# A change to a kernel

A Trainium2 kernel in raw Bass. Each change is traced through the code before it is run; then its result is given, and at the end why.

## The inputs

From the reference program:

~~~python
D_MODEL = 1024
BATCH = 1
SEQ = 1024
DEPTH = 1
CONV_WIDTH = D_MODEL
CONV_K = 3
N_Q_HEADS = 16
N_KV_HEADS = 4
HEAD_DIM = 64
ATTN_WIDTH = N_Q_HEADS * HEAD_DIM
KV_WIDTH = N_KV_HEADS * HEAD_DIM
WINDOW = 128
BLOCK = 128
N_BRANCHES = 2
EPS = 1e-6
NEG_INF = -1e30
IN_SIZES = (CONV_WIDTH, CONV_WIDTH, CONV_WIDTH, CONV_WIDTH,
            ATTN_WIDTH, KV_WIDTH, KV_WIDTH, ATTN_WIDTH,
            N_BRANCHES * D_MODEL)
IN_COLS = sum(IN_SIZES)
SPLIT_POINTS = tuple(int(c) for c in np.cumsum(IN_SIZES)[:-1])
N_MEM = 256
MIX_WIDTH = D_MODEL
POOL_WIDTH = MIX_WIDTH // 2
POOL_GROUPS = 4
POOL_GROUP_DIM = POOL_WIDTH // POOL_GROUPS
POOL_WINDOWS = (2, 4, 8, 16)
GLA_VALUE_WIDTH = MIX_WIDTH - POOL_WIDTH
GLA_KEY_WIDTH = GLA_VALUE_WIDTH // 2
GLA_HEADS = 4
GLA_DK = GLA_KEY_WIDTH // GLA_HEADS
GLA_DV = GLA_VALUE_WIDTH // GLA_HEADS
GLA_GATE_RANK = 16
GLA_GATE_NORMALIZER = 16.0
GLA_CHUNK = 64
OFF_Q = POOL_WIDTH
OFF_K = OFF_Q + GLA_KEY_WIDTH
XATTN_HEADS = 4
def setup_inputs(seed=0):
    out = dict(first_inputs(seed))
    for name, value in second_inputs(seed + 1).items():
        if name != "x":
            out[name + "_2"] = value
    return out
def setup_inputs(seed=0):
    import zlib
    import numpy as np
    out = dict(_drawn_inputs(seed))
    spreads = {}
    factors = {'q_norm_g': 8.0,
     'k_norm_g': 8.0,
     'sinks': 25.643,
     'gate_b': 8.0,
     'gk_b_2': 3.309,
     'gla_norm_w_2': 3.01,
     'norm_xattn_w_2': 8.0,
     'norm_mem_w_2': 7.201,
     'ffn_conv_b_2': 46.766,
     'norm_ffn_w_2': 8.0}
    for name, (base, spread) in spreads.items():
        noise = np.random.default_rng([zlib.crc32(name.encode()), seed]).standard_normal(out[name].shape)
        drawn = base * np.exp(spread * noise) if base else spread * noise
        out[name] = __import__('jax').numpy.asarray(drawn.astype(out[name].dtype))
    for name, factor in factors.items():
        out[name] = (out[name] * factor).astype(out[name].dtype)
    return out
~~~

## The kernel

This version passes the check below. Parts that the changes do not touch are left out, as marked.

~~~python
from contextlib import ExitStack
from itertools import accumulate
import concourse.bass as bass
from concourse import mybir
F32 = mybir.dt.float32
F32R = mybir.dt.float32r
U32 = mybir.dt.uint32
ALU = mybir.AluOpType
ACT = mybir.ActivationFunctionType
AX_X = mybir.AxisListType.X
P = 128
D = 1024
S = 1024
KT = D // P
HALF = 512
# ... lines 16 to 19 left out
HEADS, KV, DH = 16, 4, 64
MEM = 256
POOL_WINDOWS = (2, 4, 8, 16)
CHUNK = 64
XHEADS, XD = 4, 256
FF = 2816
FF_TILES = FF // P
# ... lines 27 to 44 left out
T_X = T_F + FILLERS
C_PLAIN = 2
# ... lines 47 to 54 stand in the diff
T_V = T_QK + 4
T_R = T_V + 4
# ... lines 57 to 69 left out
T_FF = T_XO + 8
PLAIN = 3
T_DN = T_FF + 2 * PLAIN
T_LAST = T_DN + 16
FORM_PAIRS = FF_TILES - PLAIN
WEIGHT_ORDER = ("a11", "s1", "a12", "s2", "s3", "a22", "s4")
# ... lines 76 to 84 left out
FFW = ROWS0
# ... lines 86 to 96 left out
    def link(self, ins):
        self.add(ins)
        self.eng.wait_ge(self.sem, self.value())
# ... lines 100 to 106 left out
def hybrid_then_mixer_kernel(nc, x, norm_g, w_in, conv_w, q_norm_g, k_norm_g, sinks, w_conv_out, w_attn_out,
# ... lines 108 to 112 left out
    with ctx:
        def sem(name):
            return ctx.enter_context(nc.semaphore(name))
        BIG = KT * S * 4
# ... lines 117 to 120 left out
        A, B, C, DD, E = (base0 + n * BIG for n in range(5))
        WRING = base0 + 5 * BIG
        def at(name, shape, dtype, offset):
            size = 4
            for n in shape[1:]:
                size *= n
            assert offset + size <= end0, (name, offset + size - end0)
            return nc.alloc_sbuf_tensor_at(name, shape, dtype, offset=offset)
        wbytes = KT * P * 4
        wraw = [at(f"wraw{n}", [P, KT, P], F32, WRING + n * wbytes) for n in range(2)]
        whi = [at(f"whi{n}", [P, KT, P], F32R, WRING + (2 + n) * wbytes) for n in range(2)]
        wlo = [at(f"wlo{n}", [P, KT, P], F32R, WRING + (4 + n) * wbytes) for n in range(2)]
# ... lines 133 to 140 left out
        R = keep("R", [P, S], F32)
# ... lines 142 to 149 left out
        hgb = keep("hgb", [P, 16], F32)
# ... lines 151 to 169 left out
        TMP = top[0]
# ... lines 171 to 204 left out
        C0, C1 = T_X % 2, 1 - T_X % 2
        CHK = KT // 2
# ... lines 207 to 220 left out
        cu2 = at("conv_u", [P, 2, S + 2], F32, TMP)
        cvb = at("c_form_v", [P, HALF], F32, late - 1536)
        tv = at("conv_result", [P, S], F32, E + 28672)
        zg = at("o_gate", [P, S], F32, TMP + 8224)
# ... lines 225 to 239 stand in the diff
        qk32 = at("qk32", [P, 4, S], F32, A)
        gv32 = at("gv32", [P, 4, S], F32, A + BIG // 2)
        r32 = at("r32", [P, 4, S], F32, B)
        pool32 = at("pool32", [P, 4, S], F32, B + BIG // 2)
# ... lines 244 to 287 left out
        HK = KT // 2
# ... lines 289 to 321 left out
        bank = [ctx.enter_context(nc.psum_tensor(f"bank{n}", [P, 2, HALF], F32)) for n in range(4)]
        def fill_bank(m):
            return (m - 2 * FILLERS) % 3
        def ps(n):
            return bank[n // 2][:, n % 2, :]
# ... lines 327 to 331 left out
        s_w = [sem(f"weights_loaded{n}") for n in range(2)]
        s_whi = sem("weights_hi")
        s_wlo = sem("weights_lo")
        s_acc = sem("acc_ready")
        s_free = sem("acc_free")
# ... lines 337 to 343 left out
        s_back = sem("x_back")
# ... lines 345 to 388 left out
        s_gt = sem("gate_tanh")
        s_conv_stored = sem("conv_stored")
        s_conv_back = [sem(f"conv_and_others_back{n}") for n in range(8)]
        s_chi = sem("conv_hi")
        s_clo = sem("conv_lo")
        s_mg = sem("merged_ready")
        s_mhi = sem("merged_hi")
        s_mlo = sem("merged_lo")
# ... lines 397 to 449 left out
        s_braw = sem("form_sums")
        s_bu = sem("form_terms")
        s_as = sem("weight_sums")
        s_ahi = sem("weight_forms_hi")
        s_alo = sem("weight_forms_lo")
        s_m = sem("form_products")
        s_cp = sem("form_copies")
        s_c = sem("form_results")
# ... lines 458 to 475 left out
        spill = nc.dram_tensor("x_spill", [P, KT * S], F32).ap()
        spill_v = spill.rearrange("p (k s) -> p k s", k=KT)
        conv_spill = nc.dram_tensor("conv_spill", [P, KT * S], F32).ap().rearrange("p (k s) -> p k s", k=KT)
        SPILLED = FILLERS + 2 * len(EXTRA_PAIRS)
        spilled_at = {c: n for n, c in enumerate(FILL_TILES + [c for pair in EXTRA_PAIRS for c in pair])}
        fill_spill = nc.dram_tensor("filler_spill", [P, SPILLED * S], F32).ap()\
            .rearrange("p (t s) -> p t s", t=SPILLED)
        o_spill = nc.dram_tensor("o_spill", [D, S], F32).ap()
        o_parts = o_spill.rearrange("(g d n) s -> g d n s", g=2, d=DH)
        FILLED, XR, OB, ZB, OS = s_conv_back[0:4], *s_conv_back[4:8]
        RING = 16 * FILLERS // 4
# ... lines 487 to 492 stand in the diff
        f_spill = nc.dram_tensor("ffn_spill", [P, FF_TILES * S], F32).ap().rearrange("p (t s) -> p t s", t=FF_TILES)
# ... lines 494 to 501 stand in the diff
            k0, h = {"b11": (0, 0), "b21": (HK, 0), "b22": (HK, 1), "t4": (0, 1)}[name]
# ... lines 503 to 527 left out
        def _(sp):
            def load(t, slot, src):
                if not isinstance(t, int) or t >= 2:
                    sp.wait_ge(s_wlo, t - 1)
                k = src.shape[1]
                sp.dma_start(wraw[slot][:, 0:k, :], src).then_inc(s_w[slot], 16)
            def loads(t0, n, *srcs):
                m = len(srcs)
                with sp.Fori(0, n // m) as i:
                    for j, (w, c, step) in enumerate(srcs):
                        load(m * i + (t0 + j), (t0 + j) % 2, w[:, :, bass.ds(i * step + c, 1), :]
                             .rearrange("p k t n -> p k (t n)"))
# ... lines 540 to 559 left out
            def load_conv(p, n):
# ... lines 561 to 565 left out
                sp.dma_start(wraw[slot][:, :, :], w1[:, :, c, :]).then_inc(s_w[slot], 16)
            sp.wait_ge(s_wlo, T_YB - 1)
            load_conv(0, 0)
            sp.wait_ge(s_wlo, T_YB)
            load_conv(0, 1)
            wa, wc = tiles(w_attn_out[0]), tiles(w_conv_out[0])
            for p in range(C_PAIRS):
                sp.wait_ge(s_as, 4 * p + 4)
                sp.wait_ge(s_alo, 7 * p + 3)
# ... lines 575 to 578 left out
                sp.wait_ge(s_alo, 7 * p + 6)
                if p < C_LAST:
                    load_conv(p + 1, 1)
                else:
# ... lines 583 to 591 stand in the diff
            w2v = tiles(win2[:, 8 * P:12 * P])
            w2g = tiles(win2[:, 12 * P:13 * P])
            w2r = tiles(win2[:, 12 * P + 16:16 * P + 16])
            loads(T_P, 4, (w2p, 0, 2), (w2p, 1, 2))
# ... lines 596 to 602 left out
            for j in range(len(X_TILES) + KT):
                t = T_XQ + j
                if j < len(X_TILES):
                    kind, n = X_TILES[j]
                    if kind == "o":
                        h, half = VO[n]
                        wo_h = xattn_wo_2[0][h * XD:(h + 1) * XD, half * HALF:(half + 1) * HALF]
                        if t >= 2:
                            sp.wait_ge(s_wlo, t - 1)
# ... lines 612 to 623 left out
            def load_gate(p):
                sp.dma_start(wraw[G0][:, :, :], gate_of(p + PLAIN)).then_inc(s_w[G0], 16)
# ... lines 626 to 695 left out
        def _(pool):
# ... lines 697 to 747 left out
            def load_x_again(n):
                cols = (slice(0, HALF), slice(HALF, 7 * P), slice(7 * P, S))[n]
                pool.wait_ge(OS, 32 * (4, 7, 8)[n])
                pool.wait_ge(XR if n else s_spill, 16 * n if n else 16 * KT)
                pool.dma_start(xr[:, :, cols], spill_v[:, :, cols]).then_inc(XR, 16)
# ... lines 753 to 766 left out
            def load_z(n):
                if n:
                    pool.wait_ge(s_og, n)
                pool.dma_start(zg[:, :], fill_spill[:, spilled_at[Z_A + n], :]).then_inc(ZB, 16)
            def store_conv(b):
# ... lines 772 to 781 stand in the diff
                    .then_inc(FILLED[e], 16)
            pool.wait_ge(s_braw, 16)
# ... lines 784 to 800 left out
                pool.wait_ge(FILLED[e], RING + 16)
# ... lines 802 to 811 stand in the diff
            built.link(pool.memset(cmask[0:CHUNK, CHUNK:P], 0.0))
# ... lines 813 to 823 stand in the diff
            pool.dma_start(pw[:, :, :], pool_w_2[0].rearrange("g c d -> c g d")).then_inc(s_pw_loaded, 16)
# ... lines 825 to 847 left out
        def _(pe):
            def each(sem, base):
                return lambda k, h: None if h else (sem, base + k + 1)
            def dense(t, slot, hi, lo, k_tiles=KT, ready=None, free=None):
                pe.wait_ge(s_wlo, t + 1)
                for h in range(2):
                    pe.wait_ge(s_free, 2 * t + (h - 3 if free is None else free[h]))
                    acc = ps(2 * slot + h)
                    for k in range(k_tiles):
                        if ready is not None and ready(k, h) is not None:
                            pe.wait_ge(*ready(k, h))
                        xh, xl = hi[:, k, h * HALF:(h + 1) * HALF], lo[:, k, h * HALF:(h + 1) * HALF]
                        pe.matmul(acc, whi[slot][:, k, :], xh, start=(k == 0), stop=False)
                        pe.matmul(acc, whi[slot][:, k, :], xl, start=False, stop=False)
                        last = pe.matmul(acc, wlo[slot][:, k, :], xh, start=False, stop=(k == k_tiles - 1))
                    last.then_inc(s_acc, 1)
# ... lines 864 to 1048 left out
            def conv_product(a, b, to, p, q, inc=1):
# ... lines 1050 to 1058 left out
                for k in range(CHK):
                    if p == 0 and b == "t4":
                        pe.wait_ge(s_klo, FORM0 + 12 + k + 1)
                    xh, xl = cform_of(b, k)
# ... lines 1063 to 1066 left out
            def conv_step(p, q):
# ... lines 1068 to 1070 left out
                pe.wait_ge(s_cp, 3 * p + 1)
                conv_product("s2", "t2", "y", p, q)
                conv_product(*(("s1", "t1", "z") if last else ("a12", "b21", "x")), p, q)
                pe.wait_ge(s_cp, 3 * p + 2)
# ... lines 1075 to 1077 left out
                else:
                    if p:
                        pe.wait_ge(s_c, 4 * p - 2)
                    conv_product("a11", "b11", "x", p + 1, 1 - q)
                pe.wait_ge(s_cp, 3 * p + 3)
                conv_product("a22", "t4", "y", p, q, 2 if last else 1)
                pe.wait_ge(s_c, 4 * p + 1)
                conv_product("s4", "b22", "z", p, q)
# ... lines 1086 to 1103 stand in the diff
                dense(t, t % 2, x2hi, x2lo)
            slot = T_GL % 2
            pe.wait_ge(s_wlo, T_GL + 1)
# ... lines 1107 to 1456 left out
            def last_steps(n):
                t, h, slot = T_LAST + n, n // KT, (T_LAST + n) % 2
                for k in range(FF_GROUPS[-1]):
# ... lines 1460 to 1462 left out
                    xh, xl = fhi[m][:, h * HALF:(h + 1) * HALF], flo[m][:, h * HALF:(h + 1) * HALF]
# ... lines 1464 to 1468 left out
            for n in range(2 * KT):
                pe.wait_ge(s_wlo, T_LAST + n + 1)
# ... lines 1471 to 1474 left out
            turn_result(2 * KT - 1)
# ... lines 1476 to 1482 stand in the diff
                n, m = 4 if T_W2P <= t < T_XQ else KT, 16 if t == T_GL else P
# ... lines 1484 to 1490 stand in the diff
                act.wait_ge(s_sum, 8 * (n + 1))
# ... lines 1492 to 1497 left out
            def par(dst, src):
                act.dma_start(dst, src).then_inc(s_par if n_par[0] else s_par1, 16)
# ... lines 1500 to 1503 left out
            for name, n in PARAM_ROWS:
                src = named[name]
                src = src.rearrange("a b (t n) -> (a b t) n", n=P) if name == "conv_w" \
# ... lines 1507 to 1810 left out
            act.wait_ge(s_acc, 2 * T_YB)
# ... lines 1812 to 1815 left out
            c_weight_hi("a22", 0)
            for p in range(C_PAIRS):
                conv_step(p, p % 2)
# ... lines 1819 to 1844 stand in the diff
                        split_at(i, 2, t0 + j + 2)
                        act.wait_ge(s_free, i * 4 + (2 * t0 + 2 * j + 2))
                        f = 2 * i + j
                        act.activation(hi[:, bass.ds(f, 1), :], resid[:, bass.ds(f, 1), :], ACT.Copy,
                                       scale=pcol[:, bass.ds(f + g, 1)]).then_inc(s_xhi, 1)
# ... lines 1850 to 2156 left out
            def y_begin(p, q):
                act.wait_ge(s_m, M0 + 1 if isinstance(p, int) and p == 0 else 7 * p + (M0 - 1))
                if not isinstance(p, int) or p >= 2:
                    act.wait_ge(s_c, 4 * p + (R0 - 6))
                act.activation(ps(FORM_BANKS[q]["y"]), ps(FORM_BANKS[q]["x"]), ACT.Copy).then_inc(s_cp, 1)
# ... lines 2162 to 2266 left out
        def _(dve):
            order = Tally(dve, s_dve)
            def split(t, slot):
                dve.wait_ge(s_whi, t + 1)
                n = 4 if isinstance(t, int) and T_W2P <= t < T_XQ else KT
                if isinstance(t, int) and t == T_GL:
                    dve.tensor_tensor(whi[slot][:, :, 16:32], wraw[slot][:, :, 0:16],
                                      whi[slot][:, :, 0:16].bitcast(F32), ALU.subtract).then_inc(s_wlo, 1)
                    return
                dve.tensor_tensor(wlo[slot][:, 0:n, :], wraw[slot][:, 0:n, :], whi[slot][:, 0:n, :].bitcast(F32),
                                  ALU.subtract).then_inc(s_wlo, 1)
# ... lines 2278 to 2569 left out
                    ins = dve.tensor_tensor(to, a12, caraw["s2"][:, :, :], ALU.subtract)
# ... lines 2571 to 2725 left out
            def merge(n, h):
                t = T_YB + n
                dve.wait_ge(s_gt, n + 1)
                dve.wait_ge(s_acc, 2 * t + h + 1)
# ... lines 2730 to 2765 stand in the diff
                        t, slot = 2 * i + (t0 + j), (t0 + j) % 2
                        f = 2 * i + j
                        if j == 0:
                            dve.wait_ge(s_back if n == 1 else s_x3_back, 16 * i + 16)
                        for h in range(2):
                            dve.wait_ge(s_acc, 2 * t + (h + 1))
                            r = resid[:, bass.ds(f, 1), h * HALF:(h + 1) * HALF].rearrange("p a n -> p (a n)")
                            dve.tensor_tensor(r, ps(2 * slot + h), r, ALU.add).then_inc(s_free, 1)
# ... lines 2774 to 2780 left out
            for g, w in enumerate(POOL_WINDOWS):
# ... lines 2782 to 2786 left out
                src, step, bufs = pool32[:, g, :], 1, (pa, pb)
                while step < w:
# ... lines 2789 to 2791 left out
                    src, step, bufs = dst, 2 * step, bufs[::-1]
# ... lines 2793 to 3096 left out
                    ins = dve.tensor_tensor(to, a12, araw["s2"][:, :, :], ALU.subtract)
# ... lines 3098 to 3356 left out
~~~

## The check

Each version is built for the chip and then run in the instruction-level simulator with its race detector on. The run must end, and the outputs must be finite and agree with the reference within bounds. A version can fail by a data race, a semaphore race, a deadlock, NaN or inf, wrong values, a read of memory that it has not written, or a refusal by the build. The simulator fills memory that was never written with NaN and refuses most reads of bytes that still belong to an earlier tile. The race detector takes semaphore waits and drains, with what follows from them, as order. Queue order serves between TensorE's matmuls and transposes, except in the row-tile case below; on another engine it does not order a compute instruction's write after an earlier compute instruction's read, whatever the distance. It also counts as data races, when nothing orders them, two engines on one PSUM bank and 32-partition quadrant, reads included; two matmuls from different row tiles of one tiling mode into one bank and quadrant; and two Pool instructions in which different Q7 cores both read or both write the same 16 partitions, the cores being counted from each operand's start partition. A wait on an engine's compute instruction covers its earlier compute instructions. Most reads of SBUF or PSUM bytes last written under another tensor's name are refused, padding included.

## Change 1, to the kernel above

~~~diff
--- before.py
+++ after.py
@@ -47,8 +47,8 @@
 CONV_PAIRS = 2 * KT - C_PLAIN
 C_PAIRS = CONV_PAIRS + len(EXTRA_PAIRS)
 T_YB = T_X + 2 * C_PLAIN
-T_YA = T_YB + 8
-T_WO = T_YA + 8
+Y_PAIRS = KT // 2
+T_WO = T_YB + 8
 T_P = T_WO + 8
 T_GL = T_P + 4
 T_QK = T_GL + 1
@@ -225,15 +225,28 @@
         o32 = at("o_again", [P, KT, S], F32, C)
         ohi = at("ohi", [P, KT, S], F32R, DD)
         olo = at("olo", [P, KT, S], F32R, C)
-        ycraw = at("yc_raw", [P, KT, S], F32, B)
-        ychi = at("yc_hi", [P, KT, S], F32R, A)
-        yclo = at("yc_lo", [P, KT, S], F32R, B)
         gate = [at(f"gate{n}", [P, S], F32, a) for n, a in enumerate((TMP + 8224, TMP))]
         h1 = at("h1", [P, HALF], F32, TMP + 12352)
         A, B, C, DD, E = C, DD, E, A, B
         merged = at("merged", [P, KT, S], F32, C)
         mhi = at("mhi", [P, KT, S], F32R, A)
-        mlo = at("mlo", [P, KT, S], F32R, B)
+        mlo = at("mlo", [P, KT, S], F32R, C)
+        yslot_at = {"s1": WRING + (2 + C0) * wbytes, "s3": WRING + (4 + C0) * wbytes,
+                    "s2": WRING + (2 + C1) * wbytes, "a12": WRING + (4 + C1) * wbytes,
+                    "a11": WRING + 6 * wbytes, "a22": A + 12288, "s4": TMP + 8224}
+        yahi = {n: at(f"y_{n}_hi", [P, CHK, P], F32R, a) for n, a in yslot_at.items()}
+        yalo = {n: at(f"y_{n}_lo", [P, CHK, P], F32R, a + 2048) for n, a in yslot_at.items()}
+        yaraw = {n: at(f"y_{n}_raw", [P, CHK, P], F32, yslot_at[n] + 2048) for n in ("s1", "s2", "s3")}
+        yaraw["s4"] = at("y_s4_raw", [P, CHK, P], F32, A + 8192)
+        yform_at = {"t1": DD, "b21": DD + 16384, "t2": E, "t3": E + 16384, "b11": A + 16384, "t4": B + 16384, "b22": B}
+        yfhi = {n: at(f"y_{n}_hi", [P, CHK, HALF], F32R, a) for n, a in yform_at.items()}
+        yflo = {n: at(f"y_{n}_lo", [P, CHK, HALF], F32R, a + 8192) for n, a in yform_at.items()}
+        yfraw = {n: at(f"y_{n}_raw", [P, CHK, HALF], F32, yform_at[n] + 8192) for n in ("t1", "t2", "t3", "t4", "b22")}
+        ystage = [at(f"yc_stage{n}", [P, 2, S], F32, C + 16384 + 8192 * n) for n in range(2)]
+        yb11 = [at(f"yc_b11_{n}", [P, 2, HALF], F32, a) for n, a in enumerate((C + 28672, TMP + 4096))]
+        ygate = at("y_gates", [P, 2, S], F32, TMP)
+        yu3 = at("y_form_u", [P, HALF], F32, TMP + 12352)
+        B, C = C, B
         resid = at("resid", [P, KT, S], F32, DD)
         x2hi = at("x2hi", [P, KT, S], F32R, E)
         x2lo = at("x2lo", [P, KT, S], F32R, C)
@@ -487,6 +500,11 @@
         BACK = (RING + 16, RING + 16, RING, RING, 16 * 3, 16 * KT, 16 * KT, 32 * KT)
         GATES, VO0 = s_vo_stored, 16 * KT
         FORM0 = 4
+        t4_spill = nc.dram_tensor("y_t4_spill", [P, CHK * HALF], F32).ap().rearrange("p (k s) -> p k s", k=CHK)
+        YF0, YB11, YT4, YB22 = 16, 16, 16 + CHK, 16 + 2 * CHK
+        YAS, YA0, YM, YCP, YC = 4 * C_PAIRS, 7 * C_PAIRS, 7 * C_PAIRS + 2, 3 * C_PAIRS, 4 * C_PAIRS
+        Y_LAST = Y_PAIRS - 1
+        Y_PAIR = [16 * ((T_WO + 1 - n) // 2 + 1 + C_PAIRS) for n in range(2)]
         CBANKS = ({"x": 0, "y": 1, "z": 6}, {"x": 2, "y": 3, "z": 4})
         vo_spill = nc.dram_tensor("mem_v_out_spill", [P, KT * KT * P], F32).ap()\
             .rearrange("p (f k n) -> p f k n", f=KT, k=KT)
@@ -494,8 +512,9 @@
         LASTP = FORM_PAIRS - 1
         C_LAST = C_PAIRS - 1
         C_PAIR = [16 * ((T_YB + 1 - n) // 2 + 1) for n in range(2)]
-        W_PAIR = [16 * ((T_DN + 1 - n) // 2 + 1 + C_PAIRS) for n in range(2)]
-        BRAW0, BU0, AS0, AHI0, M0, CP0, R0 = 16, 8, 4 * C_PAIRS, 7 * C_PAIRS, 7 * C_PAIRS + 1, 3 * C_PAIRS, 4 * C_PAIRS
+        W_PAIR = [16 * ((T_DN + 1 - n) // 2 + 1 + C_PAIRS + Y_PAIRS) for n in range(2)]
+        BRAW0, BU0, AS0, AHI0 = 32, 8, YAS + 4 * Y_PAIRS, YA0 + 7 * Y_PAIRS
+        M0, CP0, R0 = YM + 7 * Y_PAIRS + 1, YCP + 3 * Y_PAIRS, YC + 5 * Y_PAIRS
         TAP00, TAP0, SILU0 = KT, 4 * KT, KT
         FORM_BANKS = ({"x": 4, "y": 5, "z": 6}, {"x": 0, "y": 1, "z": 2})
         def x4_form(name, k):
@@ -583,9 +602,27 @@
                     load(T_YB + 1, (T_YB + 1) % 2, wa[:, :, 1, :])
             for n in range(2, 8):
                 load(T_YB + n, (T_YB + n) % 2, wa[:, :, n, :])
-            loads(T_YA, 8, (wc, 0, 2), (wc, 1, 2))
             wo = tiles(w_out[0])
-            loads(T_WO, 8, (wo, 0, 2), (wo, 1, 2))
+            def load_yc(p, n):
+                slot = C1 if n else C0
+                sp.dma_start(wraw[slot][:, :, :], wc[:, :, 2 * p + n, :]).then_inc(s_w[slot], 16)
+            sp.wait_ge(s_wlo, T_WO - 1)
+            load_yc(0, 0)
+            sp.wait_ge(s_wlo, T_WO)
+            load_yc(0, 1)
+            for p in range(Y_PAIRS):
+                sp.wait_ge(s_as, YAS + 4 * p + 4)
+                sp.wait_ge(s_alo, YA0 + 7 * p + 3)
+                if p < Y_LAST:
+                    load_yc(p + 1, 0)
+                else:
+                    load(T_WO, T_WO % 2, wo[:, :, 0, :])
+                sp.wait_ge(s_alo, YA0 + 7 * p + 6)
+                if p < Y_LAST:
+                    load_yc(p + 1, 1)
+                else:
+                    load(T_WO + 1, (T_WO + 1) % 2, wo[:, :, 1, :])
+            loads(T_WO + 2, 6, (wo, 2, 2), (wo, 3, 2))
             win2 = w_in_2[0]
             w2p = tiles(win2[:, 0:4 * P])
             w2q = tiles(win2[:, 4 * P:8 * P])
@@ -772,10 +809,17 @@
                 pool.wait_ge(s_tap, 4 * b + 4)
                 pool.dma_start(conv_spill[:, b, :], tv[:, :]).then_inc(s_conv_stored, 16)
             def load_gate(n):
-                if n >= 2:
+                to = ygate[:, n % 2, :] if n >= KT else gate[n % 2][:, :]
+                if n >= KT + 2:
+                    pool.wait_ge(s_mg, 3 * ((n - KT) // 2))
+                elif n == KT + 1:
+                    pool.wait_ge(s_clo, YB11 + CHK)
+                elif n == KT:
+                    pool.wait_ge(s_free, 2 * T_WO)
+                elif n >= 2:
                     pool.wait_ge(s_free, 2 * (T_YB + n - 2) + 2)
                 j = spilled_at[(G_A if n >= KT else G_B) + n % KT]
-                pool.dma_start(gate[n % 2][:, :], fill_spill[:, j, :]).then_inc(GATES[n % 2], 16)
+                pool.dma_start(to, fill_spill[:, j, :]).then_inc(GATES[n % 2], 16)
             def store_extra(e):
                 pool.wait_ge(s_c, 4 * (CONV_PAIRS + e) + 4)
                 pool.dma_start(fill_spill[:, FILLERS + 2 * e:FILLERS + 2 * e + 2, :], cu2[:, :, 2:2 + S])\
@@ -802,10 +846,51 @@
             load_gate(1)
             pool.wait_ge(s_m, 7 * C_PAIRS + 1)
             pool.wait_ge(s_conv_stored, 16 * KT)
-            for f in range(KT):
-                pool.dma_start(ycraw[:, f, :], conv_spill[:, f, :]).then_inc(s_conv_back[f], 16)
-            for n in range(2, 2 * KT):
+            def load_chunk(k):
+                if k >= 2:
+                    pool.wait_ge(s_clo, 4 * (k - 1))
+                    pool.wait_ge(s_conv_stored, 16 * (KT + k - 1))
+                for m in range(2):
+                    f = k + CHK * m
+                    pool.dma_start(ystage[k % 2][:, m, :], conv_spill[:, f, :]).then_inc(s_conv_back[f], 16)
+            def store_t4(k):
+                pool.wait_ge(s_braw, YF0 + 4 * k + 4)
+                pool.dma_start(t4_spill[:, k, :], ystage[k % 2][:, 0, HALF:S]).then_inc(s_conv_stored, 16)
+            load_chunk(0)
+            load_chunk(1)
+            load_gate(2)
+            store_t4(0)
+            load_gate(3)
+            load_chunk(2)
+            store_t4(1)
+            load_gate(4)
+            load_chunk(3)
+            store_t4(2)
+            load_gate(5)
+            store_t4(3)
+            load_gate(6)
+            pool.wait_ge(s_clo, 4 * CHK)
+            for k in range(CHK):
+                pool.dma_start(yb11[k // 2][:, k % 2, :], conv_spill[:, k, 0:HALF]).then_inc(s_conv_back[k], 16)
+            load_gate(7)
+            pool.wait_ge(s_conv_stored, 16 * (KT + CHK))
+            pool.wait_ge(s_m, YM)
+            for k in range(CHK):
+                pool.dma_start(yfraw["t4"][:, k, :], t4_spill[:, k, :]).then_inc(s_conv_back[k], 16)
+            load_gate(KT + 1)
+            pool.wait_ge(s_acc, 2 * T_WO)
+            for k in range(CHK):
+                pool.dma_start(yfraw["b22"][:, k, :], conv_spill[:, CHK + k, HALF:S])\
+                    .then_inc(s_conv_back[CHK + k], 16)
+            load_gate(KT)
+            for n in range(KT + 2, 2 * KT):
                 load_gate(n)
+            pool.wait_ge(s_m, YM + 7 * Y_LAST + 5)
+            for n in range(4):
+                if n:
+                    pool.wait_ge(s_back, 16 * n)
+                pool.dma_start(resid[:, 2 * n:2 * n + 2, :], spill_v[:, 2 * n:2 * n + 2, :]).then_inc(s_back, 16)
+            pool.wait_ge(s_mg, 3 * Y_PAIRS)
             built.link(pool.memset(cmask[:, :], 1.0))
             built.link(pool.affine_select(out=cmask[:, :], in_=cmask[:, :], compare_op=ALU.is_ge, fill=0.0,
                                           base=0, pattern=[[1, P]], channel_multiplier=-1))
@@ -813,11 +898,6 @@
             for n in range(16):
                 built.link(pool.memset(rcnt[:, n:n + 1], 1.0 / (n + 1)))
             assert built.n == LATE_CONSTS
-            pool.wait_ge(s_acc, 2 * T_WO)
-            for n in range(4):
-                if n:
-                    pool.wait_ge(s_back, 16 * n)
-                pool.dma_start(resid[:, 2 * n:2 * n + 2, :], spill_v[:, 2 * n:2 * n + 2, :]).then_inc(s_back, 16)
             for f in range(KT):
                 sum_squares(1, f, f % 2)
             pool.wait_ge(s_ms, 4)
@@ -1086,18 +1166,70 @@
             conv_product("a11", "b11", "x", 0, 0)
             for p in range(C_PAIRS):
                 conv_step(p, p % 2)
-            for n in range(8):
+            for n in range(7):
                 if n == 1:
                     pe.wait_ge(s_c, 4 * C_LAST + 2)
                 dense(T_YB + n, (T_YB + n) % 2, ohi, olo,
                       ready=(lambda k, h: None if h else (s_zlo, k + 1)) if n == 0 else None)
-            dense(T_YA, T_YA % 2, ychi, yclo, ready=lambda k, h: None if h else (s_clo, k + 1))
-            for n in range(1, 8):
-                dense(T_YA + n, (T_YA + n) % 2, ychi, yclo)
+            def by_k(t, slot, hi, lo, order):
+                pe.wait_ge(s_wlo, t + 1)
+                pe.wait_ge(s_free, 2 * t - 2)
+                for n, k in enumerate(order):
+                    for h in range(2):
+                        acc = ps(2 * slot + h)
+                        xh, xl = hi[:, k, h * HALF:(h + 1) * HALF], lo[:, k, h * HALF:(h + 1) * HALF]
+                        pe.matmul(acc, whi[slot][:, k, :], xh, start=(n == 0), stop=False)
+                        pe.matmul(acc, whi[slot][:, k, :], xl, start=False, stop=False)
+                        last = pe.matmul(acc, wlo[slot][:, k, :], xh, start=False, stop=(n == KT - 1))
+                        if n == KT - 1:
+                            last.then_inc(s_acc, 1)
+                    if n == CHK - 1:
+                        last.then_inc(s_m, 1)
+            by_k(T_WO - 1, (T_WO - 1) % 2, ohi, olo, (4, 5, 6, 7, 0, 1, 2, 3))
+            def y_product(a, b, to, p, q, inc=1):
+                onto = (a, b) not in (("a11", "b11"), ("s1", "t1"))
+                pe.wait_ge(s_alo, YA0 + 7 * p + (WEIGHT_ORDER.index(a) + 1))
+                o = ps(CBANKS[q][to])
+                if p == 0 and to == "x":
+                    pe.wait_ge(s_free, 2 * T_WO - 2)
+                if p == 1 and to == "x":
+                    pe.wait_ge(s_free, 2 * T_WO)
+                for k in range(CHK):
+                    if p == 0 and b in ("b11", "t4", "b22"):
+                        pe.wait_ge(s_clo, {"b11": YB11, "t4": YT4, "b22": YB22}[b] + k + 1)
+                    xh, xl = yfhi[b][:, k, :], yflo[b][:, k, :]
+                    pe.matmul(o, yahi[a][:, k, :], xh, start=(k == 0 and not onto), stop=False, skip_group_check=True)
+                    pe.matmul(o, yahi[a][:, k, :], xl, start=False, stop=False, skip_group_check=True)
+                    last = pe.matmul(o, yalo[a][:, k, :], xh, start=False, stop=(k == CHK - 1), skip_group_check=True)
+                last.then_inc(s_m, inc)
+            def y_step(p, q):
+                last = p == Y_LAST
+                if not last:
+                    y_product("s1", "t1", "z", p, q)
+                pe.wait_ge(s_cp, YCP + 3 * p + 1)
+                y_product("s2", "t2", "y", p, q)
+                y_product(*(("s1", "t1", "z") if last else ("a12", "b21", "x")), p, q)
+                pe.wait_ge(s_cp, YCP + 3 * p + 2)
+                y_product("s3", "t3", "y", p, q)
+                if last:
+                    y_product("a12", "b21", "x", p, q)
+                else:
+                    if p:
+                        pe.wait_ge(s_mg, 3 * p - 1)
+                    y_product("a11", "b11", "x", p + 1, 1 - q)
+                pe.wait_ge(s_cp, YCP + 3 * p + 3)
+                y_product("a22", "t4", "y", p, q, 2 if last else 1)
+                pe.wait_ge(s_c, YC + 5 * p + 1)
+                y_product("s4", "b22", "z", p, q)
+            y_product("a11", "b11", "x", 0, 0)
+            for p in range(Y_PAIRS):
+                y_step(p, p % 2)
+            M_READY = {0: (2, 2, 5, 7, 7, 7, 8, 8), 1: (8, 8, 8, 8, 8, 8, 9, 9)}
             with pe.Fori(0, 4) as i:
                 for j in range(2):
-                    dense(2 * i + (T_WO + j), (T_WO + j) % 2, mhi, mlo,
-                          ready=lambda k, h: (s_mlo, k + h + 1) if h == 0 or k == KT - 1 else None)
+                    if j == 1:
+                        pe.wait_ge(s_mg, 3 * Y_LAST + 2)
+                    dense(2 * i + (T_WO + j), (T_WO + j) % 2, mhi, mlo, ready=lambda k, h: (s_mlo, M_READY[h][k]))
             dense(T_P, T_P % 2, x2hi, x2lo, ready=each(s_xlo, 0))
             mean_square(1)
             for t in range(T_P + 1, T_GL):
@@ -1476,7 +1608,7 @@
         @block.scalar
         def _(act):
             def split(t, slot):
-                pairs = (C_PAIRS if t >= T_YB else 0) + (FORM_PAIRS if t >= T_DN else 0)
+                pairs = (C_PAIRS if t >= T_YB else 0) + (Y_PAIRS if t >= T_WO else 0) + (FORM_PAIRS if t >= T_DN else 0)
                 act.wait_ge(s_w[slot], 16 * (t // 2 + 1 + pairs))
                 if t >= 2:
                     act.wait_ge(s_acc, 2 * (t - 1))
@@ -1484,7 +1616,7 @@
                 act.activation(whi[slot][:, 0:n, 0:m], wraw[slot][:, 0:n, 0:m], ACT.Copy).then_inc(s_whi, 1)
             def split_at(i, m, t0):
                 slot = t0 % 2
-                act.wait_ge(s_w[slot], i * (8 * m) + 16 * (t0 // 2 + 1 + C_PAIRS))
+                act.wait_ge(s_w[slot], i * (8 * m) + 16 * (t0 // 2 + 1 + C_PAIRS + Y_PAIRS))
                 act.wait_ge(s_acc, i * (2 * m) + 2 * (t0 - 1))
                 act.activation(whi[slot][:, :, :], wraw[slot][:, :, :], ACT.Copy).then_inc(s_whi, 1)
             def root(n):
@@ -1819,26 +1951,124 @@
             def gate_tanh(n):
                 act.wait_ge(GATES[n % 2], 16 * (n // 2 + 1))
                 c = n + 8 if n < KT else n - KT
-                act.activation(gate[n % 2][:, :], gate[n % 2][:, :], ACT.Tanh, scale=0.5, bias=hgb[:, c:c + 1])\
-                    .then_inc(s_gt, 1)
+                g = ygate[:, n % 2, :] if n >= KT else gate[n % 2][:, :]
+                act.activation(g, g, ACT.Tanh, scale=0.5, bias=hgb[:, c:c + 1]).then_inc(s_gt, 1)
+            def y_form_hi(name, k):
+                src = yfraw[name][:, k, :] if name in yfraw else None
+                if name in ("t1", "t2", "t3"):
+                    act.wait_ge(s_braw, YF0 + 4 * k + {"t1": 1, "t3": 2, "t2": 3}[name])
+                if name == "b21":
+                    act.wait_ge(s_conv_back[CHK + k], BACK[CHK + k] + 16)
+                    src = ystage[k % 2][:, 1, 0:HALF]
+                if name == "b11":
+                    act.wait_ge(s_conv_back[k], BACK[k] + 32)
+                    act.wait_ge(s_m, YM)
+                    src = yb11[k // 2][:, k % 2, :]
+                if name == "t4":
+                    act.wait_ge(s_conv_back[k], BACK[k] + 48)
+                if name == "b22":
+                    act.wait_ge(s_conv_back[CHK + k], BACK[CHK + k] + 32)
+                act.activation(yfhi[name][:, k, :], src, ACT.Copy).then_inc(s_chi, 1)
+            def y_weight_hi(name, p):
+                src = {"a11": wraw[C0][:, 0:CHK, :], "a12": wraw[C0][:, CHK:KT, :],
+                       "a22": wraw[C1][:, CHK:KT, :]}.get(name)
+                if src is None:
+                    act.wait_ge(s_as, YAS + 4 * p + {"s1": 1, "s2": 2, "s4": 3, "s3": 4}[name])
+                    src = yaraw[name][:, :, :]
+                else:
+                    at_ = C1 if name == "a22" else C0
+                    act.wait_ge(s_w[at_], 16 * p + Y_PAIR[at_])
+                if p == 0:
+                    if name == "a11":
+                        act.wait_ge(s_c, YC)
+                    if name in ("a12", "a22"):
+                        act.wait_ge(s_acc, 2 * T_WO)
+                    if name == "s4":
+                        act.wait_ge(s_free, 2 * T_WO - 2)
+                elif name == "a11":
+                    act.wait_ge(s_m, YM + (1 if p == 1 else 7 * p - 8))
+                elif name in ("a12", "a22", "s4"):
+                    act.wait_ge(s_m, YM + 7 * p + {"a12": -3, "a22": 0, "s4": 1}[name])
+                act.activation(yahi[name][:, :, :], src, ACT.Copy).then_inc(s_ahi, 1)
+            def y_begin(p, q):
+                act.wait_ge(s_m, YM + (7 * p - 1 if p else 1))
+                if p == 1:
+                    act.wait_ge(s_free, 2 * T_WO)
+                if p >= 2:
+                    act.wait_ge(s_mg, 3 * p - 4)
+                act.activation(ps(CBANKS[q]["y"]), ps(CBANKS[q]["x"]), ACT.Copy).then_inc(s_cp, 1)
+            def y_copy_v(p, q):
+                act.wait_ge(s_m, YM + 7 * p + (2 if p == Y_LAST else 3))
+                if p:
+                    act.wait_ge(s_mg, 3 * p)
+                act.activation(cvb[:, :], ps(CBANKS[q]["y"]), ACT.Copy).then_inc(s_cp, 1)
+            def y_copy_u3(p, q):
+                act.wait_ge(s_m, YM + 7 * p + (4 if p == Y_LAST else 5))
+                if p:
+                    act.wait_ge(s_mg, 3 * p - 2)
+                act.activation(yu3[:, :], ps(CBANKS[q]["y"]), ACT.Copy).then_inc(s_cp, 1)
+            def merged_hi(f, n, cols=slice(0, S)):
+                act.wait_ge(s_mg, n)
+                act.activation(mhi[:, f, cols], merged[:, f, cols], ACT.Copy).then_inc(s_mhi, 1)
             for n in range(KT):
                 gate_tanh(n)
-                split(T_YB + n + 2, (T_YB + n) % 2)
-                act.wait_ge(s_conv_back[n], BACK[n] + 16)
-                act.activation(ychi[:, n, :], ycraw[:, n, :], ACT.Copy).then_inc(s_chi, 1)
-            def merged_hi(f, n, cols):
-                act.wait_ge(s_mg, n)
-                act.activation(mhi[:, f, cols], merged[:, f, cols], ACT.Copy).then_inc(s_mhi, 1)
-            for n in range(KT - 1):
-                gate_tanh(KT + n)
-                if n:
-                    merged_hi(n - 1, 2 * n, slice(0, S))
-                split(T_YA + n + 2, (T_YA + n) % 2)
-            gate_tanh(2 * KT - 1)
-            merged_hi(KT - 2, 2 * KT - 2, slice(0, S))
-            merged_hi(KT - 1, 2 * KT - 1, slice(0, HALF))
-            split(T_WO + 1, (T_WO + 1) % 2)
-            merged_hi(KT - 1, 2 * KT, slice(HALF, S))
+                if n < KT - 2:
+                    split(T_YB + n + 2, (T_YB + n) % 2)
+                if n < CHK:
+                    y_form_hi("t1", n)
+                    y_form_hi("b21", n)
+                    y_form_hi("t3", n)
+                    y_form_hi("t2", n)
+            y_weight_hi("a11", 0)
+            y_weight_hi("s1", 0)
+            for k in range(CHK):
+                y_form_hi("b11", k)
+            y_weight_hi("a12", 0)
+            y_weight_hi("s2", 0)
+            y_weight_hi("s3", 0)
+            y_begin(0, 0)
+            y_weight_hi("a22", 0)
+            for k in range(CHK):
+                y_form_hi("t4", k)
+            def y_step(p, q):
+                y_weight_hi("s4", p)
+                if p == Y_LAST:
+                    y_copy_v(p, q)
+                    merged_hi(4, 3 * p)
+                    merged_hi(5, 3 * p)
+                    y_copy_u3(p, q)
+                    split(T_WO, T_WO % 2)
+                    act.wait_ge(s_alo, YA0 + 7 * p + 7)
+                    merged_hi(2, 6)
+                    gate_tanh(KT + 2 * p)
+                    gate_tanh(KT + 2 * p + 1)
+                    act.wait_ge(s_m, YM + 7 * p + 5)
+                    split(T_WO + 1, (T_WO + 1) % 2)
+                    merged_hi(7, 3 * p + 1, slice(HALF, S))
+                    act.wait_ge(s_m, YM + 7 * p + 7)
+                    merged_hi(3, 6)
+                    merged_hi(slice(6, 8), 3 * p + 2, slice(0, HALF))
+                    merged_hi(6, 3 * p + 3, slice(HALF, S))
+                    return
+                y_weight_hi("a11", p + 1)
+                y_copy_v(p, q)
+                if p == 0:
+                    for k in range(CHK):
+                        y_form_hi("b22", k)
+                if p == 1:
+                    merged_hi(0, 3)
+                    merged_hi(1, 3)
+                y_weight_hi("s1", p + 1)
+                y_weight_hi("a12", p + 1)
+                y_weight_hi("s2", p + 1)
+                y_copy_u3(p, q)
+                y_weight_hi("s3", p + 1)
+                gate_tanh(KT + 2 * p)
+                gate_tanh(KT + 2 * p + 1)
+                y_begin(p + 1, 1 - q)
+                y_weight_hi("a22", p + 1)
+            for p in range(Y_PAIRS):
+                y_step(p, p % 2)
             def residual(n, t0, hi, g):
                 with act.Fori(0, 4) as i:
                     for j in range(2):
@@ -2730,36 +2960,184 @@
                 dve.scalar_tensor_tensor(out=h1[:, :], in0=gate[n % 2][:, h * HALF:(h + 1) * HALF], scalar=1.0,
                                          in1=ps(2 * (t % 2) + h), op0=ALU.add, op1=ALU.mult).then_inc(s_free, 1)
                 dve.wait_ge(s_free, 2 * t + h + 1)
-                m = merged[:, n % KT, h * HALF:(h + 1) * HALF]
-                if n < KT:
-                    order.link(dve.tensor_scalar(m, h1[:, :], 0.5, None, ALU.mult))
-                else:
-                    dve.scalar_tensor_tensor(out=m, in0=h1[:, :], scalar=0.5, in1=m, op0=ALU.mult,
-                                             op1=ALU.add).then_inc(s_mg, 1)
-                    dve.wait_ge(s_mg, 2 * (n - KT) + h + 1)
-            def merged_lo(f, n, cols):
+                if h == 0 and n in (4, 6):
+                    dve.wait_ge(s_conv_stored, 16 * (KT + (3 if n == 4 else 4)))
+                order.link(dve.tensor_scalar(merged[:, n, h * HALF:(h + 1) * HALF], h1[:, :], 0.5, None, ALU.mult))
+            def merged_lo(f, n, cols=slice(0, S)):
                 dve.wait_ge(s_mhi, n)
                 dve.tensor_tensor(mlo[:, f, cols], merged[:, f, cols], mhi[:, f, cols].bitcast(F32), ALU.subtract)\
                     .then_inc(s_mlo, 1)
-            for n in range(KT):
+            def y_form_lo(name, k, n):
+                dve.wait_ge(s_chi, n)
+                src = yfraw[name][:, k, :] if name in yfraw else \
+                    ystage[k % 2][:, 1, 0:HALF] if name == "b21" else yb11[k // 2][:, k % 2, :]
+                dve.tensor_tensor(yflo[name][:, k, :], src, yfhi[name][:, k, :].bitcast(F32), ALU.subtract)\
+                    .then_inc(s_clo, 1)
+            def y_forms(k):
+                m = YF0 + 4 * k
+                dve.wait_ge(s_conv_back[k], BACK[k] + 16)
+                dve.wait_ge(s_conv_back[CHK + k], BACK[CHK + k] + 16)
+                b11, b12, b21, b22 = (ystage[k % 2][:, a, h * HALF:(h + 1) * HALF] for a in range(2) for h in range(2))
+                t1, t2, t3 = (yfraw[n][:, k, :] for n in ("t1", "t2", "t3"))
+                dve.tensor_tensor(t1, b12, b11, ALU.subtract).then_inc(s_braw, 1)
+                dve.tensor_tensor(t3, b22, b12, ALU.subtract).then_inc(s_braw, 1)
+                dve.wait_ge(s_braw, m + 1)
+                dve.tensor_tensor(t2, b22, t1, ALU.subtract).then_inc(s_braw, 1)
+                dve.wait_ge(s_braw, m + 3)
+                dve.tensor_tensor(b12, b21, t2, ALU.subtract).then_inc(s_braw, 1)
+                dve.wait_ge(s_braw, m + 4)
+                for n, name in enumerate(("t1", "b21", "t3", "t2")):
+                    y_form_lo(name, k, 4 * k + n + 1)
+            def y_weight_sum(name, p):
+                g, v = wraw[C0], wraw[C1]
+                a11, a12, a21, a22 = g[:, 0:CHK, :], g[:, CHK:KT, :], v[:, 0:CHK, :], v[:, CHK:KT, :]
+                to = yaraw[name][:, :, :]
+                if name == "s1":
+                    dve.wait_ge(s_w[C1], 16 * p + Y_PAIR[C1])
+                    if p:
+                        dve.wait_ge(s_m, YM + 7 * p - 5)
+                    else:
+                        dve.wait_ge(s_acc, 2 * (T_WO - 1))
+                    ins = dve.tensor_tensor(to, a21, a22, ALU.add)
+                if name == "s2":
+                    dve.wait_ge(s_w[C0], 16 * p + Y_PAIR[C0])
+                    if p:
+                        dve.wait_ge(s_m, YM + 7 * p - 4)
+                    else:
+                        dve.wait_ge(s_acc, 2 * T_WO)
+                    dve.wait_ge(s_as, YAS + 4 * p + 1)
+                    ins = dve.tensor_tensor(to, yaraw["s1"][:, :, :], a11, ALU.subtract)
+                if name == "s4":
+                    if p:
+                        dve.wait_ge(s_alo, YA0 + 7 * p)
+                    dve.wait_ge(s_as, YAS + 4 * p + 2)
+                    ins = dve.tensor_tensor(to, a12, yaraw["s2"][:, :, :], ALU.subtract)
+                if name == "s3":
+                    if p:
+                        dve.wait_ge(s_m, YM + 7 * p - 2)
+                    ins = dve.tensor_tensor(to, a11, a21, ALU.subtract)
+                ins.then_inc(s_as, 1)
+            def y_weight_lo(name, p):
+                src = {"a11": wraw[C0][:, 0:CHK, :], "a12": wraw[C0][:, CHK:KT, :],
+                       "a22": wraw[C1][:, CHK:KT, :]}.get(name)
+                dve.wait_ge(s_ahi, YA0 + 7 * p + (WEIGHT_ORDER.index(name) + 1))
+                if name == "s1":
+                    dve.wait_ge(s_as, YAS + 4 * p + 2)
+                if name == "s2":
+                    dve.wait_ge(s_as, YAS + 4 * p + 3)
+                if src is None:
+                    src = yaraw[name][:, :, :]
+                dve.tensor_tensor(yalo[name][:, :, :], src, yahi[name][:, :, :].bitcast(F32), ALU.subtract)\
+                    .then_inc(s_alo, 1)
+            def y22(p, q):
+                dve.wait_ge(s_cp, YCP + 3 * p + 3)
+                dve.tensor_tensor(yu3[:, :], ps(CBANKS[q]["z"]), yu3[:, :], ALU.add).then_inc(s_c, 1)
+            def y22_gated(p):
+                dve.wait_ge(s_gt, KT + 2 * p + 2)
+                dve.wait_ge(s_c, YC + 5 * p + 1)
+                dve.scalar_tensor_tensor(out=yu3[:, :], in0=ygate[:, 1, HALF:S], scalar=1.0, in1=yu3[:, :],
+                                         op0=ALU.add, op1=ALU.mult).then_inc(s_c, 1)
+            def y22_merged(p):
+                dve.wait_ge(s_c, YC + 5 * p + 2)
+                m = merged[:, 2 * p + 1, HALF:S]
+                dve.scalar_tensor_tensor(out=m, in0=yu3[:, :], scalar=0.5, in1=m, op0=ALU.mult, op1=ALU.add)\
+                    .then_inc(s_mg, 1)
+            def y11_y21_gated(p, q):
+                dve.wait_ge(s_m, YM + 7 * p + 7)
+                xy = bank[CBANKS[q]["x"] // 2][:, :, :]
+                dve.scalar_tensor_tensor(out=xy, in0=ygate[:, :, 0:HALF], scalar=1.0, in1=xy,
+                                         op0=ALU.add, op1=ALU.mult).then_inc(s_c, 1)
+            def y11_y21_merged(p, q):
+                dve.wait_ge(s_c, YC + 5 * p + 3)
+                m = merged[:, 2 * p:2 * p + 2, 0:HALF]
+                dve.scalar_tensor_tensor(out=m, in0=bank[CBANKS[q]["x"] // 2][:, :, :], scalar=0.5, in1=m,
+                                         op0=ALU.mult, op1=ALU.add).then_inc(s_mg, 1)
+            def y12(p, q):
+                dve.wait_ge(s_m, YM + 7 * p + 8)
+                dve.tensor_tensor(cvb[:, :], ps(CBANKS[q]["z"]), cvb[:, :], ALU.add).then_inc(s_c, 1)
+            def y12_gated(p):
+                dve.wait_ge(s_c, YC + 5 * p + 4)
+                dve.scalar_tensor_tensor(out=cvb[:, :], in0=ygate[:, 0, HALF:S], scalar=1.0, in1=cvb[:, :],
+                                         op0=ALU.add, op1=ALU.mult).then_inc(s_c, 1)
+            def y12_merged(p):
+                dve.wait_ge(s_c, YC + 5 * p + 5)
+                m = merged[:, 2 * p, HALF:S]
+                dve.scalar_tensor_tensor(out=m, in0=cvb[:, :], scalar=0.5, in1=m, op0=ALU.mult, op1=ALU.add)\
+                    .then_inc(s_mg, 1)
+            for n in range(KT - 1):
                 for h in range(2):
                     merge(n, h)
-                split(T_YB + n + 2, (T_YB + n) % 2)
-                dve.wait_ge(s_chi, n + 1)
-                dve.tensor_tensor(yclo[:, n, :], ycraw[:, n, :], ychi[:, n, :].bitcast(F32), ALU.subtract)\
-                    .then_inc(s_clo, 1)
-            for n in range(KT - 1):
-                for h in range(2):
-                    merge(KT + n, h)
-                split(T_YA + n + 2, (T_YA + n) % 2)
-                if n:
-                    merged_lo(n - 1, n, slice(0, S))
-            merge(2 * KT - 1, 0)
-            merged_lo(KT - 2, KT - 1, slice(0, S))
-            merged_lo(KT - 1, KT, slice(0, HALF))
-            merge(2 * KT - 1, 1)
-            split(T_WO + 1, (T_WO + 1) % 2)
-            merged_lo(KT - 1, KT + 1, slice(HALF, S))
+                if n < KT - 2:
+                    split(T_YB + n + 2, (T_YB + n) % 2)
+                if n < CHK:
+                    y_forms(n)
+            y_weight_lo("a11", 0)
+            y_weight_sum("s1", 0)
+            for k in range(CHK):
+                y_form_lo("b11", k, YB11 + k + 1)
+            y_weight_sum("s2", 0)
+            y_weight_lo("s1", 0)
+            y_weight_sum("s4", 0)
+            y_weight_sum("s3", 0)
+            y_weight_lo("a12", 0)
+            y_weight_lo("s2", 0)
+            merge(KT - 1, 0)
+            merge(KT - 1, 1)
+            y_weight_lo("s3", 0)
+            y_weight_lo("a22", 0)
+            for k in range(CHK):
+                y_form_lo("t4", k, YT4 + k + 1)
+            def y_step(p, q):
+                if p:
+                    y12(p - 1, 1 - q)
+                y_weight_lo("s4", p)
+                if p:
+                    y12_gated(p - 1)
+                if p == Y_LAST:
+                    y12_merged(p - 1)
+                    merged_lo(4, 3)
+                    merged_lo(5, 4)
+                    y22(p, q)
+                    split(T_WO, T_WO % 2)
+                    merged_lo(2, 5)
+                    y22_gated(p)
+                    y22_merged(p)
+                    split(T_WO + 1, (T_WO + 1) % 2)
+                    y11_y21_gated(p, q)
+                    merged_lo(7, 6, slice(HALF, S))
+                    y11_y21_merged(p, q)
+                    merged_lo(3, 7)
+                    merged_lo(slice(6, 8), 8, slice(0, HALF))
+                    return
+                y_weight_lo("a11", p + 1)
+                if p:
+                    y12_merged(p - 1)
+                if p == 0:
+                    for k in range(CHK):
+                        y_form_lo("b22", k, YB22 + k + 1)
+                y_weight_sum("s1", p + 1)
+                if p == 1:
+                    merged_lo(0, 1)
+                    merged_lo(1, 2)
+                y_weight_sum("s2", p + 1)
+                y_weight_lo("s1", p + 1)
+                y_weight_sum("s4", p + 1)
+                y_weight_lo("a12", p + 1)
+                y22(p, q)
+                y_weight_sum("s3", p + 1)
+                y_weight_lo("s2", p + 1)
+                y_weight_lo("s3", p + 1)
+                y22_gated(p)
+                y11_y21_gated(p, q)
+                y22_merged(p)
+                y11_y21_merged(p, q)
+                y_weight_lo("a22", p + 1)
+            for p in range(Y_PAIRS):
+                y_step(p, p % 2)
+            y12(Y_LAST, Y_LAST % 2)
+            y12_gated(Y_LAST)
+            y12_merged(Y_LAST)
+            merged_lo(6, 9, slice(HALF, S))
             def residual(n, t0, hi, lo, g):
                 with dve.Fori(0, 4) as i:
                     for j in range(2):
~~~

### Trace

1. Hunks in order.
 - Constants: `T_YA` goes, `Y_PAIRS` = 4, `T_WO = T_YB + 8`.
 - Buffers: `ycraw/ychi/yclo` go. `mlo` moves onto `merged`'s base. New y weight slots, forms, `ystage`, `yb11`, `ygate`, `yu3`; B and C swap.
 - Bases: `YF0..YC`, `Y_PAIR`, `W_PAIR`, `M0/CP0/R0`; new DRAM `t4_spill`.
 - SP: `load_yc` pairs. Pool: `load_chunk`, `store_t4`, `load_gate` reordered, `resid` load moved up.
 - PE: `by_k`, `y_product`, `y_step`, `M_READY`.
 - ACT and DVE: forms, weight hi/lo, copies, gated merges.

2. Semaphore totals. Does `s_m` reach `M0`? Conv ends at 7·C_PAIRS+1. `by_k` adds 1 after k=7, giving YM. The first a11 gives YM+1, and four steps of 7 (the last has a22 with inc 2) give YM+29, which equals `M0`. `s_braw` runs 16 to 32 = `BRAW0`; `s_as` gets 4 and `s_alo` 7 per pair; `s_c` gets 5 per pair, so `R0` = YC+20. `s_clo` is 16 for chunks, then b11 to 20, t4 to 24, b22 to 28, matching YB11, YT4, YB22. The ACT and DVE orders both follow `WEIGHT_ORDER`.

3. Addresses. Call the pre-rotation bases a..e, so A=c, B=d, C=e, DD=a, E=b. b11 takes c+16384, which is olo[4..7]; t4 takes ohi[4..7]. `by_k` reads k=4..7 first and then raises `s_m`; `act.wait_ge(s_m, YM)` and pool's `pool.wait_ge(s_m, YM)` guard those halves. b22 at d, a22 at c+12288 and raw s4 at c+8192 come after `s_acc` 2·T_WO. On DVE the s4 sum follows the s2 sum, which holds that wait.

4. Weight slots reused per pair. A non-last step moves `s_m` by s1 +2, s2 +3, a12 +4, s3 +5, a11' +6, a22 +7, s4 +8. Rewrites for p wait 7p-5 (s1), 7p-4 (s2), 7p-3 (a12), 7p-2 (s3), 7p (a22), 7p+1 (s4); each is the previous pair's product. At p=3 the order is s2, s1, s3, a12, a22: `y_copy_u3` waits +4 before `split(T_WO)` takes the s1/s3 slots, and +5 precedes `split(T_WO + 1)`. Nothing is overwritten early.

5. PSUM. Do x/y of pair 2 collide with pair 0? `y_product("a11", ..., p + 1, ...)` at p=1 waits `s_mg` 2, which is `y11_y21_merged(0)`. `y_begin(2)` waits the same 2. Bank z: s1 of pair 2 needs its `s_alo`, which DVE raises after `y12(0)`. PE's s4 waits `s_c` YC+5p+1, after `y22` has read z. T_WO's dense waits `s_wlo`, after pair 2's bank reads; T_WO+1 waits `s_mg` 11, the last read of x/y for pair 3. The parity of T_X, on which the bank choice rests, is left out. `y11_y21_gated` has one PSUM tensor input and an fp32 output, so it is legal.

6. Merged forms. `s_mhi` and `s_mlo` both run 0, 1, 4, 5, 2, 7hi, 3, 6:8lo, 6hi, as 1..9. `M_READY[0]` asks 5 for tile 2, 7 for 3, 8 for 6 and 7; `M_READY[1]` asks 9 for 6 and 7. These agree. `mlo` over `merged` is elementwise in place and PE reads it under its own name. mhi[4..7] lie over b11, whose last product precedes YM+23, awaited by `y_copy_v(3)`.

7. Deadlock? `y_copy_v(1)` waits `s_mg` 3; DVE reaches `y12_merged(0)` after lo s4(1) and lo a11(2), whose hi forms ACT issues before that copy. PE's `by_k` needs only merge(5). `load_gate(8)` waits merge(7), which needs `s_acc` 2·T_WO. `load_gate(KT + 1)` waits `s_clo` 20, which precedes merge(7) on DVE. No cycle appears.

8. `ystage` against `merged`. `ystage[0]` is merged[4] and [5]; `ystage[1]` is merged[6] and [7]. `store_t4(2)` reads `ystage[0][:, 0, HALF:S]`, the bytes of merged[4]'s second half. merge(4) guards its write with `dve.wait_ge(s_conv_stored, 16 * (KT + 3))` = 176. The DVE's own earlier reads are covered by its waits on its later `s_braw`, and ACT's reads by `s_chi`. What remains is whether 176 means that store 2 has landed.

9. Run pool. Base 128. store 0 is issued; `load_chunk(2)` waits 144 before store 1. `load_chunk(3)` waits 160 before store 2. After store 2 come `load_gate(5)`, waiting `s_free` 2·(T_YB+3)+2 (merge(3)), and `store_t4(3)`, waiting `s_braw` 32. No wait on 176 stands between stores 2 and 3.

10. Can store 3 be out before merge(4)'s wait passes? DVE runs merge(3), then `y_forms(3)`, which raises `s_braw` to 32, and only then merge(4). Both of pool's conditions for store 3 are therefore met ahead of the wait for 176. From 160, store 2 can supply 16 and store 3 can supply 16, or eight each. Could another line tie store 2's completion in? chunk 3's load was issued before it, and so was gate load 4, the last that merge(4) waits for through `s_gt`. None does. The Trainium skill's DMA page says that two DMAs in flight sharing one semaphore let a wait pass on the later one's increments, and that one queue does not order completion.

11. Other shared DMA semaphores. `s_back` is chained by `16 * n`. Each `s_conv_back[f]` load follows a consumer of the previous one. GATES[1] load 9 follows `gate_tanh(7)` through `s_chi` and `s_clo` 20. merge(6)'s 192 is the full total. Only 176 is a partial count with two stores open.

12. Weighing: bases, addresses, banks and product order hold in the printed lines. The fault is merge(4)'s wait at 176, which stores 2 and 3 can both meet; the same gap exposes merged[4] to store 2's read, but the ambiguous wait comes first. The forecast is a semaphore race. The doubt is whether the detector takes the two Pool-queue stores as finishing in order.

Verdict before the run: it fails with a semaphore race (chance of passing: 36 in 100).

### Result

The version failed with a semaphore race.

~~~text
SemaphoreRace: DVE (I-17022) waits for semaphore $167 conv_stored >= 176, which can be met by Pool (I-1361) (incremented it to 176) and also by Pool (I-1365) (incremented it to 192): on hardware the wait may pass after either.
~~~

## Trying a fix

Step 10 found it: DVE's wait for `conv_stored` >= 176 can pass on I-1361 (`store_t4(2)`) or I-1365 (`store_t4(3)`). Store 3 needs a wait for store 2. The patch adds a like wait on `s_conv_back[k]`, which holds each t4 load for its b11 load.

~~~diff
--- before.py
+++ after.py
@@ -868,4 +868,5 @@
             store_t4(2)
             load_gate(5)
+            pool.wait_ge(s_conv_stored, 16 * (KT + 3))
             store_t4(3)
             load_gate(6)
@@ -877,4 +878,5 @@
             pool.wait_ge(s_m, YM)
             for k in range(CHK):
+                pool.wait_ge(s_conv_back[k], BACK[k] + 32)
                 pool.dma_start(yfraw["t4"][:, k, :], t4_spill[:, k, :]).then_inc(s_conv_back[k], 16)
             load_gate(KT + 1)
~~~

Store 3's increments now follow all of store 2's, so 176 has one meaning; each t4 load likewise follows the b11 load counted in `BACK[k] + 32`. Both new waits ask only for DMAs that Pool has already issued, so no cycle arises, and no count moves. The remaining risk is a second fault that the first message hid, such as a PSUM bank or buffer whose guard rests on lines left out. Chance of passing: 77 in 100.

The patched version passed the check.

The patched version passes the check; it was not run on a chip. The wait for 176 cures the reported race and gives up the overlap of stores 2 and 3. The wait on `s_conv_back[k]` holds each t4 load for its b11 load. The change itself is kept.

## Why change 1 failed

The rule, from the message: a wait that either of two increments can meet is a race. Before the change the printed lines only waited for the full count of the conv stores on this semaphore. Stores 1 and 2 of the change are held behind 144 and 160 by `load_chunk`; store 3 had no such guard.

A chip could be harmed: `merge(4)` could overwrite `ystage[0][:, 0, HALF:S]` while store 2 still reads it, which would spoil t4 (not run).

The trace in hindsight. The forecast of a semaphore race was right, and steps 8 to 10 decided it. Step 11 is false in "Each `s_conv_back[f]` load follows a consumer of the previous one". The t4 load onto `s_conv_back[k]` waits for merge(5) in `load_gate(7)`, then 192 and YM; none needs the b11 load or its `BACK[k] + 32` reader. "Only 176 is a partial count with two stores open" holds. The message names only the stores, and no run shows that the check objects to the loads. The result settles step 12's doubt: the detector does not take two Pool-queue stores as finishing in order.

To carry over. Where several DMAs share one semaphore and a reader waits for a partial count, check that the next DMA on that semaphore is held until that count is reached or until the reader's wait has passed; issue from one queue does not do it.
